# Depthwise convolution split between TensorE shift matmuls (24 taps) and direct VectorE taps (7 taps), with the evacuation moved to VectorE

A Trainium2 kernel in raw Bass, reviewed for correctness before it was run.

## The reference

~~~python
import math
import jax, jax.numpy as jnp
from jax import lax
import numpy as np
D_MODEL = 1024
BATCH = 1
SEQ = 512
DEPTH = 2
CONV_CH = D_MODEL // 2
CONV_WIDTH = 31
DIFF_HEADS = 4
DIFF_HEAD_DIM = (D_MODEL // 2) // DIFF_HEADS // 2
DIFF_QK = 2 * DIFF_HEADS * DIFF_HEAD_DIM
DIFF_V = DIFF_HEADS * 2 * DIFF_HEAD_DIM
ROPE_THETA = 500000.0
ROT_DIM = DIFF_HEAD_DIM // 4
GDN_HEADS = 4
GDN_HEAD_DIM = (D_MODEL // 2) // GDN_HEADS
GDN_W = GDN_HEADS * GDN_HEAD_DIM
GDN_CONV = 4
GDN_CHUNK = 64
FOX_HEADS = 4
FOX_HEAD_DIM = (D_MODEL // 2) // FOX_HEADS
FOX_W = FOX_HEADS * FOX_HEAD_DIM
Q_BLOCK = 128
D_FF = ((8 * D_MODEL + 3 * 256 - 1) // (3 * 256)) * 256
EVEN_IN = 2 * CONV_CH + 2 * DIFF_QK + DIFF_V
ODD_IN = 4 * GDN_W + 2 * GDN_HEADS + 3 * FOX_W + FOX_HEADS
MIX_W = CONV_CH + DIFF_V
kernel_name = 'hybrid_conformer_diffattn_gdn_fox'
def _split(t, sizes):
    return jnp.split(t, np.cumsum(sizes)[:-1].tolist(), axis=-1)
def rms_norm(x, w, eps=1e-6):
    xf = x.astype(jnp.float32)
    y = xf * lax.rsqrt(jnp.mean(xf * xf, axis=-1, keepdims=True) + eps)
    return (y * w.astype(jnp.float32)).astype(x.dtype)
def layer_norm(x, w, b, eps=1e-5):
    xf = x.astype(jnp.float32)
    mu = jnp.mean(xf, axis=-1, keepdims=True)
    xc = xf - mu
    var = jnp.mean(xc * xc, axis=-1, keepdims=True)
    return (xc * lax.rsqrt(var + eps) * w.astype(jnp.float32) + b.astype(jnp.float32)).astype(x.dtype)
def l2_normalize(x, eps=1e-6):
    xf = x.astype(jnp.float32)
    return xf * lax.rsqrt(jnp.sum(xf * xf, axis=-1, keepdims=True) + eps)
def causal_depthwise_conv(x, w):
    K, C = w.shape
    return lax.conv_general_dilated(
        x, w[:, None, :].astype(x.dtype), window_strides=(1,), padding=[(K - 1, 0)],
        dimension_numbers=('NWC', 'WIO', 'NWC'), feature_group_count=C)
def partial_rotary(x, pos):
    half = ROT_DIM // 2
    inv_freq = 1.0 / (ROPE_THETA ** (jnp.arange(half, dtype=jnp.float32) / half))
    ang = pos.astype(jnp.float32)[:, None] * inv_freq[None, :]
    cos = jnp.cos(ang)[None, :, None, :]
    sin = jnp.sin(ang)[None, :, None, :]
    x1 = x[..., :half].astype(jnp.float32)
    x2 = x[..., half:ROT_DIM].astype(jnp.float32)
    rot = jnp.concatenate([x1 * cos - x2 * sin, x2 * cos + x1 * sin], axis=-1)
    return jnp.concatenate([rot.astype(x.dtype), x[..., ROT_DIM:]], axis=-1)
def _block_mask(i, S):
    qpos = i * Q_BLOCK + jnp.arange(Q_BLOCK)
    return jnp.arange(S)[None, :] <= qpos[:, None]
def diff_attention(q, k, v, lam):
    B_, S, H2, Dh = q.shape
    H = H2 // 2
    nb = S // Q_BLOCK
    qb = q.reshape(B_, nb, Q_BLOCK, H2, Dh).transpose(1, 0, 3, 2, 4)
    scale = Dh ** -0.5
    def block(args):
        q_i, i = args
        s = jnp.einsum('bhqd,bkhd->bhqk', q_i, k).astype(jnp.float32) * scale
        s = jnp.where(_block_mask(i, S), s, -jnp.inf)
        p = jax.nn.softmax(s, axis=-1).reshape(B_, H, 2, Q_BLOCK, S)
        w = p[:, :, 0] - lam * p[:, :, 1]
        return jnp.einsum('bhqk,bkhe->bqhe', w.astype(v.dtype), v)
    o = lax.map(block, (qb, jnp.arange(nb)))
    return o.transpose(1, 0, 2, 3, 4).reshape(B_, S, H, 2 * Dh)
def forgetting_attention(q, k, v, log_f):
    B_, S, H, D = q.shape
    nb = S // Q_BLOCK
    c = jnp.cumsum(log_f, axis=1)
    qb = q.reshape(B_, nb, Q_BLOCK, H, D).transpose(1, 0, 3, 2, 4)
    cq = c.reshape(B_, nb, Q_BLOCK, H).transpose(1, 0, 3, 2)
    ck = c.transpose(0, 2, 1)
    scale = D ** -0.5
    def block(args):
        q_i, c_i, i = args
        s = jnp.einsum('bhqd,bkhd->bhqk', q_i, k).astype(jnp.float32) * scale
        s = s + c_i[..., None] - ck[:, :, None, :]
        s = jnp.where(_block_mask(i, S), s, -jnp.inf)
        p = jax.nn.softmax(s, axis=-1)
        return jnp.einsum('bhqk,bkhd->bqhd', p.astype(v.dtype), v)
    o = lax.map(block, (qb, cq, jnp.arange(nb)))
    return o.transpose(1, 0, 2, 3, 4).reshape(B_, S, H, D)
def gated_delta_rule(q, k, v, g, beta):
    f32 = jnp.float32
    B_, S, H, Dk = q.shape
    Dv = v.shape[-1]
    C = GDN_CHUNK
    nc = S // C
    def chunks(t):
        return t.astype(f32).reshape(B_, nc, C, H, -1).transpose(0, 3, 1, 2, 4)
    q = chunks(q) * (Dk ** -0.5)
    k = chunks(k)
    v = chunks(v)
    beta = chunks(beta[..., None])[..., 0]
    g = jnp.cumsum(chunks(g[..., None])[..., 0], axis=-1)
    idx = jnp.arange(C)
    causal = idx[:, None] >= idx[None, :]
    strict = idx[:, None] > idx[None, :]
    gdiff = g[..., :, None] - g[..., None, :]
    decay = jnp.where(causal, jnp.exp(jnp.where(causal, gdiff, 0.0)), 0.0)
    k_beta = k * beta[..., None]
    a_mat = jnp.where(strict, jnp.einsum('bhncd,bhned->bhnce', k_beta, k) * decay, 0.0)
    eye = jnp.eye(C, dtype=f32)
    t_inv = lax.linalg.triangular_solve(eye + a_mat, jnp.broadcast_to(eye, a_mat.shape),
                                        left_side=True, lower=True, unit_diagonal=True)
    u = jnp.einsum('bhnce,bhned->bhncd', t_inv, v * beta[..., None])
    w = jnp.einsum('bhnce,bhned->bhncd', t_inv, k_beta * jnp.exp(g)[..., None])
    qk = jnp.where(causal, jnp.einsum('bhncd,bhned->bhnce', q, k) * decay, 0.0)
    def step(state, xs):
        q_i, k_i, u_i, w_i, g_i, qk_i = xs
        v_new = u_i - jnp.einsum('bhcd,bhde->bhce', w_i, state)
        o_i = (jnp.einsum('bhcd,bhde->bhce', q_i * jnp.exp(g_i)[..., None], state)
               + jnp.einsum('bhce,bhed->bhcd', qk_i, v_new))
        g_last = g_i[..., -1:]
        state = (state * jnp.exp(g_last)[..., None]
                 + jnp.einsum('bhcd,bhce->bhde', k_i * jnp.exp(g_last - g_i)[..., None], v_new))
        return state, o_i
    xs = tuple(jnp.moveaxis(t, 2, 0) for t in (q, k, u, w, g, qk))
    state0 = jnp.zeros((B_, H, Dk, Dv), f32)
    _, o = lax.scan(step, state0, xs)
    return o.transpose(1, 0, 3, 2, 4).reshape(B_, S, H, Dv)
def even_mixer(h, pos, w_in, conv_w, conv_b, ln_w, ln_b, lq1, lk1, lq2, lk2, subln_w, lambda_init):
    B_, S, _ = h.shape
    a_val, a_gate, q, k, v = _split(h @ w_in, [CONV_CH, CONV_CH, DIFF_QK, DIFF_QK, DIFF_V])
    u = a_val * jax.nn.sigmoid(a_gate)
    u = causal_depthwise_conv(u, conv_w) + conv_b.astype(u.dtype)
    u = jax.nn.silu(layer_norm(u, ln_w, ln_b))
    q = partial_rotary(q.reshape(B_, S, 2 * DIFF_HEADS, DIFF_HEAD_DIM), pos)
    k = partial_rotary(k.reshape(B_, S, 2 * DIFF_HEADS, DIFF_HEAD_DIM), pos)
    v = v.reshape(B_, S, DIFF_HEADS, 2 * DIFF_HEAD_DIM)
    f32 = jnp.float32
    lam = (jnp.exp(jnp.sum(lq1.astype(f32) * lk1.astype(f32)))
           - jnp.exp(jnp.sum(lq2.astype(f32) * lk2.astype(f32))) + lambda_init)
    o = diff_attention(q, k, v, lam)
    o = rms_norm(o, subln_w) * (1.0 - lambda_init)
    return jnp.concatenate([u, o.reshape(B_, S, DIFF_V)], axis=-1)
def odd_mixer(h, sconv_w, w_in, a_log, dt_bias, gnorm_w, f_bias):
    B_, S, _ = h.shape
    f32 = jnp.float32
    qkv_c, z_c, b_c, a_c, q_d, k_d, v_d, f_d = _split(
        h @ w_in, [3 * GDN_W, GDN_W, GDN_HEADS, GDN_HEADS, FOX_W, FOX_W, FOX_W, FOX_HEADS])
    qkv_c = jax.nn.silu(causal_depthwise_conv(qkv_c, sconv_w))
    q_c, k_c, v_c = [t.reshape(B_, S, GDN_HEADS, GDN_HEAD_DIM) for t in _split(qkv_c, [GDN_W, GDN_W, GDN_W])]
    beta = jax.nn.sigmoid(b_c.astype(f32))
    g = -jnp.exp(a_log.astype(f32)) * jax.nn.softplus(a_c.astype(f32) + dt_bias.astype(f32))
    o_c = gated_delta_rule(l2_normalize(q_c), l2_normalize(k_c), v_c, g, beta).astype(h.dtype)
    o_c = rms_norm(o_c, gnorm_w) * jax.nn.silu(z_c.reshape(B_, S, GDN_HEADS, GDN_HEAD_DIM))
    log_f = jax.nn.log_sigmoid(f_d.astype(f32) + f_bias.astype(f32))
    o_d = forgetting_attention(q_d.reshape(B_, S, FOX_HEADS, FOX_HEAD_DIM),
                               k_d.reshape(B_, S, FOX_HEADS, FOX_HEAD_DIM),
                               v_d.reshape(B_, S, FOX_HEADS, FOX_HEAD_DIM), log_f)
    return jnp.concatenate([o_c.reshape(B_, S, GDN_W), o_d.reshape(B_, S, FOX_W)], axis=-1)
def setup_inputs(seed: int = 0) -> dict:
    key = jax.random.key(seed)
    ks = jax.random.split(key, 32)
    n_even = (DEPTH + 1) // 2
    n_odd = DEPTH // 2
    f32 = jnp.float32
    def nrm(k, shape, scale):
        return jax.random.normal(k, shape, f32) * scale
    dt = jnp.exp(jax.random.uniform(ks[17], (n_odd, GDN_HEADS), f32, math.log(1e-3), math.log(1e-1)))
    return {
        'x': nrm(ks[0], (BATCH, SEQ, D_MODEL), 1.0),
        'mix_norm_w': 1.0 + nrm(ks[1], (DEPTH, D_MODEL), 0.02),
        'ffn_norm_w': 1.0 + nrm(ks[2], (DEPTH, D_MODEL), 0.02),
        'final_norm_w': 1.0 + nrm(ks[3], (D_MODEL,), 0.02),
        'w_in_even': nrm(ks[4], (n_even, D_MODEL, EVEN_IN), D_MODEL ** -0.5),
        'conv_w': nrm(ks[5], (n_even, CONV_WIDTH, CONV_CH), CONV_WIDTH ** -0.5),
        'conv_b': nrm(ks[6], (n_even, CONV_CH), 0.02),
        'conv_ln_w': 1.0 + nrm(ks[7], (n_even, CONV_CH), 0.02),
        'conv_ln_b': nrm(ks[8], (n_even, CONV_CH), 0.02),
        'lambda_q1': nrm(ks[9], (n_even, DIFF_HEAD_DIM), 0.1),
        'lambda_k1': nrm(ks[10], (n_even, DIFF_HEAD_DIM), 0.1),
        'lambda_q2': nrm(ks[11], (n_even, DIFF_HEAD_DIM), 0.1),
        'lambda_k2': nrm(ks[12], (n_even, DIFF_HEAD_DIM), 0.1),
        'diff_subln_w': 1.0 + nrm(ks[13], (n_even, 2 * DIFF_HEAD_DIM), 0.02),
        'gdn_conv_w': nrm(ks[14], (n_odd, GDN_CONV, 3 * GDN_W), GDN_CONV ** -0.5),
        'w_in_odd': nrm(ks[15], (n_odd, D_MODEL, ODD_IN), D_MODEL ** -0.5),
        'gdn_a_log': jnp.log(jax.random.uniform(ks[16], (n_odd, GDN_HEADS), f32, 1.0, 16.0)),
        'gdn_dt_bias': dt + jnp.log(-jnp.expm1(-dt)),
        'gdn_norm_w': 1.0 + nrm(ks[18], (n_odd, GDN_HEAD_DIM), 0.02),
        'fox_forget_bias': nrm(ks[19], (n_odd, FOX_HEADS), 0.1),
        'w_out': nrm(ks[20], (DEPTH, MIX_W, D_MODEL), MIX_W ** -0.5),
        'w_gate': nrm(ks[21], (DEPTH, D_MODEL, D_FF), D_MODEL ** -0.5),
        'w_up': nrm(ks[22], (DEPTH, D_MODEL, D_FF), D_MODEL ** -0.5),
        'w_down': nrm(ks[23], (DEPTH, D_FF, D_MODEL), D_FF ** -0.5),
    }
def reference(x, mix_norm_w, ffn_norm_w, final_norm_w, w_in_even, conv_w, conv_b, conv_ln_w, conv_ln_b,
              lambda_q1, lambda_k1, lambda_q2, lambda_k2, diff_subln_w, gdn_conv_w, w_in_odd,
              gdn_a_log, gdn_dt_bias, gdn_norm_w, fox_forget_bias, w_out, w_gate, w_up, w_down):
    pos = jnp.arange(x.shape[1])
    for l in range(DEPTH):
        i = l // 2
        h = rms_norm(x, mix_norm_w[l])
        if l % 2 == 0:
            lambda_init = 0.8 - 0.6 * math.exp(-0.3 * l)
            y = even_mixer(h, pos, w_in_even[i], conv_w[i], conv_b[i], conv_ln_w[i], conv_ln_b[i],
                           lambda_q1[i], lambda_k1[i], lambda_q2[i], lambda_k2[i], diff_subln_w[i],
                           lambda_init)
        else:
            y = odd_mixer(h, gdn_conv_w[i], w_in_odd[i], gdn_a_log[i], gdn_dt_bias[i], gdn_norm_w[i],
                          fox_forget_bias[i])
        x = x + y @ w_out[l]
        h = rms_norm(x, ffn_norm_w[l])
        x = x + (jax.nn.silu(h @ w_gate[l]) * (h @ w_up[l])) @ w_down[l]
    return rms_norm(x, final_norm_w)
_drawn_inputs = setup_inputs
def setup_inputs(seed=0):
    import zlib
    import numpy as np
    out = dict(_drawn_inputs(seed))
    spreads = {}
    factors = {'ffn_norm_w': 3.038,
     'final_norm_w': 8.989,
     'conv_b': 2.944,
     'conv_ln_w': 5.114,
     'conv_ln_b': 6.334,
     'lambda_q1': 5.861,
     'lambda_k1': 8.0,
     'diff_subln_w': 4.659,
     'gdn_norm_w': 52.101,
     'fox_forget_bias': 31.203,
     'lambda_q2': 8.0,
     'lambda_k2': 8.0}
    for name, (base, spread) in spreads.items():
        noise = np.random.default_rng([zlib.crc32(name.encode()), seed]).standard_normal(out[name].shape)
        drawn = base * np.exp(spread * noise) if base else spread * noise
        out[name] = __import__('jax').numpy.asarray(drawn.astype(out[name].dtype))
    for name, factor in factors.items():
        out[name] = (out[name] * factor).astype(out[name].dtype)
    return out
~~~

## The kernel before

This version passed the check below.

Parts that the change does not touch are left out, as marked.

~~~python
import math
import numpy as np
import concourse.bass as bass
from concourse import mybir
P = 128
S = 512
D = 1024
NB = S // P
KD = D // P
FF = 2816
KF = FF // P
H = 4
TAPS, GTAPS = 31, 4
TILE = 1024
BIG = -1.0e30
T_IN0 = 0
T_OUT0 = T_IN0 + 20
T_GU0 = T_OUT0 + KD
T_DN0 = T_GU0 + 2 * KF
T_IN1 = T_DN0 + KF
T_OUT1 = T_IN1 + 29
T_GU1 = T_OUT1 + KD
T_DN1 = T_GU1 + 2 * KF
N_TILES = T_DN1 + KF
# ... lines 25 to 29 left out
E_OUT1 = E_IN1 + 28
E_GU1 = E_OUT1 + KD
E_DN1 = E_GU1 + 2 * KF
HEAD_TILE = 4
RING = 4
RAW = 2
FIRST = 4
WARM = 3
LAST_ADDED = 4
LATE = KF % RING
V_NORM = 0
V_CONVW = 40
V_CONVB = V_CONVW + 4 * TAPS + 4
V_LNW = V_CONVB + 4
V_LNB = V_LNW + 4
V_SUBLN = V_LNB + 4
V_GCONV = V_SUBLN + 1
V_GNORM = V_GCONV + 12 * GTAPS
V_LAM = V_GNORM + 1
V_STACK = V_LAM + 4
V_PICK = V_STACK + 32
V_SPLIT = V_PICK + 16
N_VEC = V_SPLIT + 4
PICK_CUM, PICK_K, PICK_Q, PICK_FORGET = 0, 4, 8, 12
GROUPS, SHIFTS, TAP_STEPS = 4, 4, 8
REPLICATE_AFTER = (13, 19, 23, 24)
UNROLLED = 28
PAD, REP = TAPS - 1, S + 4 * TAP_STEPS - 4
LAG = 6
LEVELS = [1, 2, 4, 8, 16, 32, 64]
def odd_tile(e):
    return T_IN1 + e + (1 if e >= HEAD_TILE else 0)
PE_STEPS, ACT_STEPS, DVE_STEPS, POOL_STEPS = 27, 19, 21, 3
STEP_T0, STEP_Z1, STEP_W, STEP_V, STEP_O, STEP_S, STEP_N, STEP_B = 3, 4, 21, 22, 23, 24, 25, 26
STEP_Z6 = STEP_Z1 + 15
SLOTS = (("g", 0, 0), ("g", 0, 1), ("q", 2), ("q", 3), ("g", 1, 0), ("g", 1, 1), ("q", 4), ("q", 5), ("c", 0), ("g", 2, 0), ("g", 2, 1),
         ("q", 6), ("q", 7), ("g", 3, 0), ("g", 3, 1), ("c", 1), ("c", 2), ("c", 3))
HEAD_SLOTS = (("q", 0), ("q", 1))
QK_TILE_1 = T_IN0 + 5
def slot_tile(n):
    return T_IN0 + 6 + n - sum(s[0] == "c" for s in SLOTS[:n])
def even_order():
    order = []
    order += [("v", 0), ("cw", 0), ("v", 1), ("cw", 1), ("v", 2), ("norm", 0), ("v", 3), ("norm_bc", 0), ("v_evac", 0), ("cw", 2)]
    order += [("qk", (0, part)) for part in range(4)] + [("qk_evac", 0), ("cw", 3)]
    order += [("qk", (1, 0)), ("qk", (1, 1)), ("rope", 0), ("qk", (1, 2)), ("qk", (1, 3)), ("qk_evac", 1)]
    for n, slot in enumerate(SLOTS):
        kind = slot[0]
        last = SLOTS[n - 1] if n else ("q", 1)
        after = [[], [], [], []]
        if last[0] == "q":
            after[0].append(("rope", last[1]))
        if last[0] == "g" and last[2] == 1:
            after[0].append(("gate", last[1]))
        if 3 <= n < 17:
            after[1].append(("diff_t", n - 3))
        if 2 <= n < 17:
            after[1].append(("diff_w", n - 2))
        if last[0] != "c":
            after[1].append(("lo", QK_TILE_1 + RING if not n else slot_tile(n - 1) + RING))
        if 1 <= n < 17:
            after[2].append(("diff_s", n - 1))
            after[3].append(("diff_m", n - 1))
        if n in (6, 10, 14):
            after[2].append(("diff_v", (n - 6) // 4))
        if n == 16:
            after[3] += [("sub_sum", 0), ("sub_ms", 0), ("sub_root", 0), ("sub_rec", 0)]
        if n == 17:
            after[0] += [("diff_t", 14), ("diff_w", 15), ("sub_bc", 0)]
            after[1] += [("sub_mul", 0), ("sub_bc", 1), ("sub_hi", 0)]
            after[2] += [("diff_t", 15), ("sub_mul", 1), ("sub_lo", 0), ("sub_hi", 1), ("sub_bc", 2)]
            after[3] += [("diff_v", 3), ("sub_mul", 2), ("sub_hi", 2), ("sub_lo", 1)]
        for part in range(4):
            if kind == "c":
                order.append(("conv", (slot[1], part)))
            elif kind == "q":
                order.append(("qk", (slot[1], part)))
            else:
                order.append(("val_gate", (n, part)))
            if part < 3 or n < 17:
                order += after[part]
        order.append({"c": ("conv_evac", slot[1]), "q": ("qk_evac", slot[1]), "g": ("gate_evac", n)}[kind])
        if kind == "c" and slot[1]:
            order.append(("ln_add", slot[1]))
        if slot == ("g", 3, 1):
            order.append(("replicate", 2))
        if slot == ("c", 1):
            order.append(("replicate", 3))
    order += after[3]
    order += [("sub_lo", 2), ("ln_sum", 0)] + [("ln_centre", c) for c in range(4)]
    order += [("out_heads", (0, 0, 2)), ("sub_sum", 1), ("out_heads", (0, 2, 3)), ("sub_ms", 1), ("sub_root", 1), ("sub_rec", 1),
              ("ln_sq_add", 1), ("ln_sq_add", 2), ("out_heads", (1, 0, 3)), ("ln_sq_add", 3), ("sub_bc", 3), ("sub_mul", 3), ("sub_hi", 3),
              ("sub_lo", 3), ("ln_var_sum", 0), ("out_heads", (2, 0, 3)), ("ln_var", 0), ("ln_root", 0), ("ln_rec", 0), ("ln_bc", 0),
              ("out_heads", (3, 0, 3))]
    order += [("out_heads", (n, 3, 4)) for n in range(4)]
    for c in range(4):
        order += [("ln_scale", c), ("conv_silu", c)]
        if c:
            order.append(("conv_lo", c - 1))
    return order + [("conv_lo", 3)]
PLAN = ("tktttktatbttattttbtatbtttatabtatbabatabtabtabtatbtabtabtabtatbeeooabeotbeeaoeoebooeeaobeoateebtoaeae"
        "oobaoboabaattbatbabtbatttttaeeoobeotttatebeooattbtteeooabteeooabteoteoeoaeeoaoeebaoeoteaeotbooaeetot"
# ... lines 132 to 135 left out
def odd_streams():
# ... lines 137 to 139 left out
    for e in range(12, 28):
        tiles += [("tile", (e, part)) for part in range(4)] + [("evac", e)]
        if e >= 24:
            tiles.append(("z_silu", e - 24))
    partial = [("out1", (n, k)) for n in range(RING) for k in range(H)]
    gated = [item for a in range(NB) for item in (("gy", a), ("gy_lo", a))]
    return {"a": gdn_steps(0), "b": gdn_steps(1), "e": fox(0), "o": fox(1), "t": tiles, "k": [("tok", 6), ("tok", 7)], "p": partial, "y": gated}
def odd_order():
    streams = {name: iter(items) for name, items in odd_streams().items()}
    order = [next(streams[name]) for name in PLAN]
    assert all(not list(left) for left in streams.values())
    return order
LAMBDA_INIT = 0.8 - 0.6 * math.exp(-0.3 * 0)
def shape_constants():
# ... lines 154 to 162 left out
    for b in LEVELS:
        parts.append(((row // (2 * b) == col // (2 * b)) & (row % (2 * b) < b) & (col % (2 * b) >= b)) * 1.0)
    const = np.concatenate(parts, axis=1).astype(np.float32)
    half = 8
    inv = (1.0 / (np.float32(500000.0) ** (np.arange(half, dtype=np.float32) / half))).astype(np.float32)
    ang = np.arange(S, dtype=np.float32)[:, None] * inv[None, :]
    cos, sin = np.cos(ang).astype(np.float32).T, np.sin(ang).astype(np.float32).T
    rc, rs, perm = np.ones((P, S)), np.zeros((P, S)), np.zeros((P, P))
    for p in range(P):
        q = p % 64
        if q < half:
            rc[p], rs[p], perm[p + half, p] = cos[q], -sin[q], 1.0
        elif q < 2 * half:
            rc[p], rs[p], perm[p - half, p] = cos[q - half], sin[q - half], 1.0
    rope = np.concatenate([rc, rs, perm], axis=1).astype(np.float32)
    return const, rope
def build(nc, x_d, w_d, vec_d, row_d, const_d, rope_d, out_d):
    f32, f32r, i32, bf16 = mybir.dt.float32, mybir.dt.float32r, mybir.dt.int32, mybir.dt.bfloat16
    ALU, ACT, AX = mybir.AluOpType, mybir.ActivationFunctionType, mybir.AxisListType
    DH = 128
    SC_FOX = float(DH) ** -0.5
    SC_DIFF = 0.125
# ... lines 185 to 207 left out
    TOP = 229344
# ... lines 209 to 271 left out
    FT, _ = at("FT", [2, NB, P], f32, at_z + 2 * S * 4)
# ... lines 273 to 291 left out
    PS = nc.alloc_psum_tensor("PS", [P, 8, S], f32)
# ... lines 293 to 303 left out
    def fox_out(h, m):
        return AA[:, h, m] if h < H - 1 else last_fox[:, m]
    def vcol(n):
        return vec[:, n:n + 1]
    def conv_bank(c):
        return 2 + SLOTS.index(("c", c)) % 2
    sems = {}
    def sem(name):
        if name not in sems:
            sems[name] = nc.alloc_semaphore(name)
# ... lines 314 to 323 left out
    X_PART = (0, 1, 2, 2, 3, 3, 4, 4)
# ... lines 325 to 338 left out
    UNITS = [(h, i) for h in range(H) for i in range(NB)]
    FINAL = 4
    QK_BANK = [4, 5] + [2 + n % 2 for n, s in enumerate(SLOTS) if s[0] == "q"]
    QK_TILE = [T_IN0 + 4, T_IN0 + 5] + [slot_tile(n) for n, s in enumerate(SLOTS) if s[0] == "q"]
    DIFF_T, DIFF_V = 0, 1
    SUB_BANK, SUB_STAT = (5, 4, 5, 7), (4, 6)
    LN_MEAN, LN_VAR, LN_BC = 4, 5, 4
    SUB_COLS = ((0, 12), (12, 16))
    ROWS_BANK = 7
    TOK_BANK = (4, 5, 4, 5, 4, 5, 6, 7)
# ... lines 349 to 351 left out
    def _(sp):
# ... lines 353 to 368 left out
        def replicate(c):
            sp.wait_ge(sem("gated"), c + 1)
            if c == 1:
                sp.wait_ge(sem("conv_mm"), 1)
            elif c >= 2:
                sp.wait_ge(tile_used, T_OUT0)
            dst = replicas[c]
            for sh in range(SHIFTS):
                for g in range(GROUPS if c < 2 else GROUPS // 2):
                    sp.dma_start(dst[32 * sh:32 * sh + 32, g], ub[c % 2][32 * g:32 * g + 32, sh:sh + REP]).then_inc(sem(f"replicated{c}"), 16)
        for t in range(FIRST, UNROLLED):
            sp.wait_ge(hi_ready[raw_before(t) % RING], slot_round(raw_before(t)))
# ... lines 381 to 387 left out
        with sp.Fori(UNROLLED // RING, N_TILES // RING) as r:
            for j in range(RING):
# ... lines 390 to 393 left out
                src = w_d[bass.ds(r * RING + j, 1)].rearrange("a p c -> (a p) c")
                sp.dma_start(raw[:, j % RAW], src).then_inc(raw_loaded[j % RAW], 16)
        for t in range(N_TILES // RING * RING, N_TILES):
            sp.wait_ge(hi_ready[(t - RAW) % RING], slot_round(t - RAW))
# ... lines 398 to 434 left out
    def _(act):
# ... lines 436 to 443 left out
        def feed_hi_(s, n):
            nc.scalar.activation(HH[:, n, 0], xT[:, n], ACT.Copy, scale=vcol(V_NORM + KD * s + n)).then_inc(feed_hi, 1)
        def feed_square(s, n):
            if n >= 4 and (s < FINAL or n - 4 <= LAST_ADDED):
# ... lines 448 to 501 left out
        def diff_exp(u):
            n = (u % NB + 1) * P
            for m in range(2):
# ... lines 505 to 507 left out
                nc.scalar.activation(pbuf[:, u % 2, m, 0:n], PS[:, 4 + 2 * (u % 2) + m, 0:n], ACT.Exp,
                                     bias=amax[:, u % 2, m:m + 1],
                                     accum_out=asum[:, u % 2, m:m + 1]).then_inc(sem("diff_exp"), 1)
        def wt_copy(u, sem_t, sem_c, dst, bank, sem_pv):
# ... lines 512 to 514 left out
                act.wait_ge(sem(sem_pv), h - 1)
            nc.scalar.activation(dst[:, h % 2, 0:i + 1, blk(i)],
                                 PS[:, bank, 0:(i + 1) * P].rearrange("p (j c) -> p j c", c=P),
                                 ACT.Copy).then_inc(sem(sem_c), 1)
        for kind, a in even_order():
            if kind == "qk" and a == (0, 0):
                act.wait_ge(sem("masks_loaded"), 16)
                nc.scalar.activation(mask16[:, 0], ident, ACT.Copy).then_inc(sem("mask16"), 1)
                nc.scalar.activation(mask16[:, 1], cmask, ACT.Copy).then_inc(sem("mask16"), 1)
            if kind == "v":
                hi(a + RING)
            elif kind == "norm":
                norm_root(0)
            elif kind == "v_evac":
                act.wait_ge(sem("lam_sum"), 1)
                nc.scalar.activation(lam[:, 4:6], PS[:, 6, 0:2], ACT.Exp).then_inc(sem("lam_exp"), 1)
            elif kind == "qk_evac":
                hi(QK_TILE[a] + RING)
            elif kind == "gate_evac":
                c, m = SLOTS[a][1:]
                hi(slot_tile(a) + RING)
                if m:
                    act.wait_ge(evacuated, slot_tile(a) + 1)
                    nc.scalar.activation(sqb[:, c % 2], sqb[:, c % 2], ACT.Sigmoid).then_inc(sem("gate_sig"), 1)
            elif kind == "conv_evac":
                act.wait_ge(sem("conv_mm"), a + 1)
                nc.scalar.activation(cacc[:, a], PS[:, conv_bank(a)], ACT.Identity, bias=vcol(V_CONVB + a)).then_inc(sem("conv_done"), 1)
            elif kind == "replicate":
                act.wait_ge(sem("gated"), a + 1)
                act.wait_ge(tile_used, T_OUT0)
                for sh in range(SHIFTS):
                    for g in range(GROUPS // 2, GROUPS):
                        nc.scalar.dma_start(replicas[a][32 * sh:32 * sh + 32, g], ub[a % 2][32 * g:32 * g + 32, sh:sh + REP]).then_inc(sem(f"replicated{a}"), 16)
            elif kind == "diff_m":
                diff_exp(a)
            elif kind == "diff_t":
                wt_copy(a, "diff_t", "diff_wt", WT, DIFF_T, "diff_pv")
            elif kind == "diff_v":
                act.wait_ge(sem("diff_pv"), a + 1)
                nc.scalar.activation(oT[:, a], PS[:, DIFF_V], ACT.Copy)
                nc.scalar.activation(osq[:, a], PS[:, DIFF_V], ACT.Square).then_inc(sem("diff_osq"), 1)
            elif kind == "ln_centre":
                act.wait_ge(sem("ln_centred"), a + 1)
                nc.scalar.activation(lnsq[:, a], cacc[:, a], ACT.Square).then_inc(sem("ln_sq"), 1)
            elif kind == "ln_root":
                act.wait_ge(sem("ln_var"), 1)
                nc.scalar.activation(lst[:, 4:8], lst[:, 4:8], ACT.Sqrt).then_inc(sem("ln_root"), 1)
            elif kind == "conv_silu":
                act.wait_ge(sem("ln_scaled"), a + 1)
                nc.scalar.activation(ytmp[:, a], cacc[:, a], ACT.Silu, bias=vcol(V_LNB + a),
                                     scale=vcol(V_LNW + a)).then_inc(sem("y_tmp"), 1)
                act.wait_ge(sem("y_tmp"), a + 1)
                nc.scalar.activation(AA[:, 4 + a, 0], ytmp[:, a], ACT.Copy).then_inc(sem("y_hi"), 1)
# ... lines 568 to 591 left out
        for e in range(12):
# ... lines 593 to 600 left out
            act.wait_ge(evacuated, E_IN1 + e + 1)
            nc.scalar.activation(hbuf[:, e % 2], cin[:, 0:S], ACT.Copy, scale=vcol(V_GCONV + GTAPS * e)).then_inc(sem("first_tap"), 1)
            if e == 11:
                tok_copy(5)
# ... lines 605 to 633 left out
        def gdn(i, k):
            st, j = i % 2, i // 2
            X, Y = 4 + 2 * st, 5 + 2 * st
# ... lines 637 to 714 left out
    def _(dve):
        V = nc.vector
# ... lines 717 to 725 left out
        def add_square(s, n):
# ... lines 727 to 729 left out
            if n == 1:
                if s:
                    dve.wait_ge(norm_sum, s)
                V.tensor_tensor(ssq[:], squares[:, 0], squares[:, 1], ALU.add).then_inc(ssq_done, 1)
            else:
                dve.wait_ge(ssq_done, 7 * s + n - 1)
                V.tensor_tensor(ssq[:], ssq[:], squares[:, n % 4], ALU.add).then_inc(ssq_done, 1)
        def norm_rstd_tokens(s, sums):
            dve.wait_ge(norm_sum, s + 1)
            V.tensor_scalar(nst[:], sums, 1.0 / D, 1e-6, ALU.mult, ALU.add).then_inc(norm_ms, 1)
            dve.wait_ge(norm_sqrt, s + 1)
            V.reciprocal(rtok[:], nst[:]).then_inc(norm_tok, 1)
# ... lines 742 to 750 left out
        def residual(n, e, bank):
            V.tensor_tensor(xT[:, n], xT[:, n], PS[:, bank], ALU.add).then_inc(evacuated, 1)
            dve.wait_ge(evacuated, e + 1)
        def ffn(s, tg, eg, last):
# ... lines 755 to 831 left out
        def rope_finish(j):
# ... lines 833 to 837 left out
            dve.wait_ge(sem("rope_sin"), j + 1)
            V.tensor_tensor(dst, dst, sqb[:, j % 2], ALU.add).then_inc(sem("qk_ready"), 1)
        def diff_max(u):
            n = (u % NB + 1) * P
# ... lines 842 to 844 left out
        def diff_combine(u):
# ... lines 846 to 852 left out
            V.scalar_tensor_tensor(wbuf[:, u % 2, 0:n], pbuf[:, u % 2, 1, 0:n], arec[:, u % 2, 1:2],
                                   pbuf[:, u % 2, 0, 0:n], ALU.mult, ALU.add).then_inc(sem("diff_w"), 1)
        def y_lo(k, chunk, src):
            dve.wait_ge(sem("y_hi"), k)
            V.tensor_tensor(AA[:, chunk, 1], src, AA[:, chunk, 0].bitcast(f32), ALU.subtract).then_inc(y_ready, 1)
        def filter_weights(c):
            some = slice(GROUPS * TAP_STEPS * c, GROUPS * TAP_STEPS * (c + 1))
            n = GROUPS * TAP_STEPS
            w = vec[:, V_CONVW + some.start:V_CONVW + some.stop]
            V.tensor_tensor(cw[:, some], vec[:, V_STACK:V_STACK + 32].unsqueeze(1).broadcast_to([P, n, 32]),
                            w.unsqueeze(2).broadcast_to([P, n, 32]), ALU.mult).then_inc(sem("filter"), 1)
        for kind, a in even_order():
# ... lines 865 to 872 left out
            elif kind == "v_evac":
                dve.wait_ge(sem("lam_exp"), 1)
                link(V.tensor_tensor(lam[:, 6:7], lam[:, 5:6], lam[:, 4:5], ALU.subtract))
                link(V.tensor_scalar(lam[:, 7:8], lam[:, 6:7], -LAMBDA_INIT, None, ALU.add))
                dve.wait_ge(tile_used, 4)
                for b in range(NB):
                    V.tensor_scalar(vtk[:, b], PS[:, b], rtok[:, b:b + 1], None, ALU.mult).then_inc(evacuated, 1)
            elif kind == "qk_evac":
                dve.wait_ge(tile_used, QK_TILE[a] + 1)
                if a >= 2:
                    dve.wait_ge(sem("gated"), {2: 1, 3: 1, 4: 2, 5: 2, 6: 3, 7: 3}[a])
                    dve.wait_ge(sem("qk_ready"), a - 1)
                V.scalar_tensor_tensor(hbuf[:, a % 2], PS[:, QK_BANK[a]], 1.0 if a % 2 else SC_DIFF, rstd[:],
                                       ALU.mult, ALU.mult).then_inc(evacuated, 1)
                if a == 0:
                    lo(QK_TILE[a] + RING)
            elif kind == "lo":
                lo(a)
            elif kind == "gate_evac":
                c, m = SLOTS[a][1:]
                dve.wait_ge(tile_used, slot_tile(a) + 1)
                if c:
                    dve.wait_ge(sem("gated"), c)
                dve.wait_ge(sem("qk_ready"), (2, 4, 6, 8)[c])
                V.tensor_tensor((hbuf, sqb)[m][:, c % 2], PS[:, 2 + a % 2], rstd[:], ALU.mult).then_inc(evacuated, 1)
            elif kind == "gate":
                dve.wait_ge(sem("gate_sig"), a + 1)
                if a < 2:
                    dve.wait_ge(sem("pad_zero"), 4)
                else:
                    dve.wait_ge(sem(f"replicated{a - 2}"), 16 * SHIFTS * GROUPS)
                V.tensor_tensor(ub[a % 2][:, PAD:PAD + S], hbuf[:, a % 2], sqb[:, a % 2], ALU.mult).then_inc(sem("gated"), 1)
            elif kind == "rope":
                rope_finish(a)
            elif kind == "diff_m":
                diff_max(a)
            elif kind == "diff_w":
                diff_combine(a)
            elif kind == "ln_add":
                dve.wait_ge(sem("conv_done"), a + 1)
                if a == 1:
                    dve.wait_ge(sem("conv_mm"), 2)
                else:
                    dve.wait_ge(sem("ln_added"), a - 1)
                V.tensor_tensor(ln_total[:], cacc[:, 0] if a == 1 else ln_total[:], cacc[:, a], ALU.add).then_inc(sem("ln_added"), 1)
            elif kind == "ln_sq_add":
                dve.wait_ge(sem("ln_sq"), a + 1)
                if a > 1:
                    dve.wait_ge(sem("ln_sq_added"), a - 1)
                V.tensor_tensor(lnsq[:, 0], lnsq[:, 0], lnsq[:, a], ALU.add).then_inc(sem("ln_sq_added"), 1)
            elif kind == "ln_centre":
                dve.wait_ge(sem("ln_mean_mm"), 1)
                V.scalar_tensor_tensor(cacc[:, a], PS[:, LN_MEAN], -1.0 / 512, cacc[:, a], ALU.mult, ALU.add).then_inc(sem("ln_centred"), 1)
            elif kind == "ln_var":
                dve.wait_ge(sem("ln_var_mm"), 1)
                V.tensor_scalar(lst[:, 4:8], PS[:, LN_VAR, 0:4], 1.0 / 512, 1e-5, ALU.mult, ALU.add).then_inc(sem("ln_var"), 1)
            elif kind == "ln_rec":
                dve.wait_ge(sem("ln_root"), 1)
                V.reciprocal(lst[:, 4:8], lst[:, 4:8]).then_inc(sem("ln_rstd"), 1)
            elif kind == "ln_scale":
                dve.wait_ge(sem("ln_rstd_bc"), 1)
                V.tensor_tensor(cacc[:, a], cacc[:, a], PS[:, LN_BC], ALU.mult).then_inc(sem("ln_scaled"), 1)
            elif kind == "conv_lo":
                y_lo(5 + a, 4 + a, ytmp[:, a])
            elif kind == "sub_ms":
                g = slice(*SUB_COLS[a])
                dve.wait_ge(sem("stat_mm"), a + 1)
                V.tensor_scalar(ost[:, 0, g], PS[:, SUB_STAT[a], g], 1.0 / P, 1e-6, ALU.mult, ALU.add).then_inc(sem("stat_ms"), 1)
                if a == 0:
                    link(V.tensor_scalar(subw[:], vcol(V_SUBLN), 1.0 - LAMBDA_INIT, None, ALU.mult))
            elif kind == "sub_rec":
                g = slice(*SUB_COLS[a])
# ... lines 945 to 958 left out
        def gates_1():
# ... lines 960 to 962 left out
            dve.wait_ge(sem("gate_tmp"), 2)
            V.tensor_tensor(z8[:, :, 0:4], baf[:, :, 4:8], srow[:, 4:8].unsqueeze(1).broadcast_to([P, NB, 4]), ALU.add)
            link(V.scalar_tensor_tensor(z8[:, :, 4:8], baf[:, :, 8:12], -1.0, srow[:, 8:12].unsqueeze(1).broadcast_to([P, NB, 4]),
                                        ALU.mult, ALU.subtract))
            V.scalar_tensor_tensor(e8[:], z8[:], -1.0, z8[:], ALU.mult, ALU.min).then_inc(sem("gate_args"), 1)
        def gates_2():
            dve.wait_ge(sem("gate_exp"), 3)
            V.tensor_scalar(e8[:], e8[:], 1.0, None, ALU.add).then_inc(sem("gate_one"), 1)
            link(V.tensor_scalar(beta[:], beta[:], 1.0, None, ALU.add))
            link(V.reciprocal(beta[:], beta[:]))
        def gates_3():
            dve.wait_ge(sem("gate_ln"), 1)
            link(V.scalar_tensor_tensor(sp8[:], z8[:], 0.0, e8[:], ALU.max, ALU.add))
            link(V.scalar_tensor_tensor(gtok[:], sp8[:, :, 0:4], -1.0, expa[:].unsqueeze(1).broadcast_to([P, NB, 4]),
                                        ALU.mult, ALU.mult))
# ... lines 978 to 999 left out
        for e in range(12):
# ... lines 1001 to 1012 left out
            for k in range(1, GTAPS):
                ins = V.scalar_tensor_tensor(hbuf[:, e % 2], cin[:, k:k + S], vcol(V_GCONV + GTAPS * e + k), hbuf[:, e % 2],
                                             ALU.mult, ALU.add)
                if k < GTAPS - 1:
                    link(ins)
# ... lines 1018 to 1028 left out
            if e == 9:
                gates_4()
                dve.wait_ge(sem("l2_mm"), 8)
                V.tensor_scalar(l2s[:].rearrange("p a b -> p (a b)"), PS[:, 7, 0:32], 1e-6, None, ALU.add).then_inc(sem("l2_ms"), 1)
            if e == 10:
                delta_scalars()
        def gdn(i, k):
            st, j = i % 2, i // 2
            X, Y = 4 + 2 * st, 5 + 2 * st
# ... lines 1038 to 1043 left out
            if k == 0:
# ... lines 1045 to 1051 left out
                dve.wait_ge(mine, base + 2)
                V.scalar_tensor_tensor(decay, decay, 0.0, over_heads(dmask), ALU.min, ALU.add).then_inc(mine, 1)
            elif k == 1:
                product(1)
# ... lines 1056 to 1075 left out
            elif k == STEP_S:
# ... lines 1077 to 1079 left out
                dve.wait_ge(mine, base + 17)
                V.tensor_tensor(St_b, St_b, hd(Y), ALU.add).then_inc(mine, 1)
            elif k == STEP_N:
                product(k)
                some = slice(4 * i, 4 * i + 4)
                V.tensor_scalar(ost[:, 0, some], PS[:, X, 0:4], 1.0 / P, 1e-6, ALU.mult, ALU.add).then_inc(mine, 1)
                dve.wait_ge(gdn_act[st], j * ACT_STEPS + 19)
                V.reciprocal(ost[:, 1, some], ost[:, 0, some]).then_inc(mine, 1)
            elif k == STEP_B:
                product(k)
                V.scalar_tensor_tensor(qT[:, :, blk(i)], qT[:, :, blk(i)], vcol(V_GNORM), hd(Y), ALU.mult, ALU.mult).then_inc(mine, 1)
        def fox_max(u):
            dve.wait_ge(sem("fox_s"), u + 1)
# ... lines 1093 to 1143 left out
        for n in range(KD):
            V.scalar_tensor_tensor(outT[:, n], xT[:, n], vcol(V_NORM + KD * FINAL + n), PS[:, 4], ALU.mult, ALU.mult).then_inc(sem("out_ready"), 1)
    @block.tensor
    def _(pe):
        def mm(out, lhsT, rhs, start=True, stop=True):
            return nc.tensor.matmul(out, lhsT, rhs, start=start, stop=stop)
        def product(out, w, x, start, stop):
            mm(out, w[0], x[0], start, False)
            mm(out, w[0], x[1], False, False)
            return mm(out, w[1], x[0], False, stop)
        def wpair(slot, cols):
            return wring[:, slot, 0, cols], wring[:, slot, 1, cols]
        def arrived(t):
            pe.wait_ge(hi_ready[t % RING], slot_round(t))
            pe.wait_ge(lo_ready[t % RING], slot_round(t))
        def stationary(t, e, src, feed=None):
            arrived(t)
            if e >= 4:
# ... lines 1162 to 1167 left out
        def moving(t0, j, e0):
# ... lines 1169 to 1176 left out
            last.then_inc(tile_used, 1)
        def token_sum(out, src, start=True, stop=True):
            return mm(out, src, ones[:, 0:1], start, stop)
        def spread(out, col):
            return mm(out, col.to_broadcast([P, P]), ident)
# ... lines 1182 to 1191 left out
        def diff_scores(u):
# ... lines 1193 to 1203 left out
            last.then_inc(sem("diff_s"), 1)
        def transpose_w(u, src, bank):
            h, i = UNITS[u]
            for j in range(i + 1):
                last = nc.tensor.transpose(PS[:, bank, blk(j)], src[:, u % 2, blk(j)], ident)
            return last
        def weighted_values(h, wt, v, bank):
# ... lines 1211 to 1213 left out
        def bank_free(n):
# ... lines 1215 to 1222 left out
            else:
                pe.wait_ge(sem("conv_done"), before[1] + 1)
        def tile_part(t, bank, part):
            for k in (2 * part, 2 * part + 1):
# ... lines 1227 to 1232 left out
        for kind, a in even_order():
# ... lines 1234 to 1254 left out
            elif kind == "qk":
                j, part = a
                if part == 0:
                    arrived(QK_TILE[j])
                    if j >= 2:
                        bank_free(SLOTS.index(("q", j)))
                tile_part(QK_TILE[j], QK_BANK[j], part)
            elif kind == "val_gate":
                n, part = a
                if part == 0:
                    arrived(slot_tile(n))
                    bank_free(n)
                tile_part(slot_tile(n), 2 + n % 2, part)
            elif kind == "conv":
                c, part = a
                if part == 0:
                    bank_free(SLOTS.index(("c", c)))
                    pe.wait_ge(sem("filter"), c + 1)
                    pe.wait_ge(sem(f"replicated{c}"), 16 * SHIFTS * GROUPS)
                src = replicas[c]
                for r in (2 * part, 2 * part + 1):
                    for g in range(GROUPS):
                        last = mm(PS[32 * g:32 * g + 32, conv_bank(c)], cw[:, (GROUPS * c + g) * TAP_STEPS + r], src[:, g, 4 * r:4 * r + S],
                                  r == 0, r == TAP_STEPS - 1)
                if part == 3:
                    last.then_inc(sem("conv_mm"), 1)
            elif kind == "rope":
                pe.wait_ge(rope_loaded, 16)
                pe.wait_ge(evacuated, QK_TILE[a] + 1)
                mm(PS[:, QK_BANK[a]], rope[:, 2 * S:], hbuf[:, a % 2]).then_inc(sem("rope_mm"), 1)
            elif kind == "diff_s":
                if a == 0:
                    pe.wait_ge(sem("mask16"), 2)
                if a % NB == 0:
                    pe.wait_ge(sem("qk_ready"), 2 * (a // NB) + 2)
                diff_scores(a)
            elif kind == "diff_t":
                pe.wait_ge(sem("diff_w"), a + 1)
                if a:
                    pe.wait_ge(sem("diff_wt"), a)
                transpose_w(a, wbuf, DIFF_T).then_inc(sem("diff_t"), 1)
            elif kind == "diff_v":
                pe.wait_ge(sem("diff_wt"), NB * (a + 1))
                if a:
                    pe.wait_ge(sem("diff_osq"), a)
                weighted_values(a, WT, vtk, DIFF_V).then_inc(sem("diff_pv"), 1)
            elif kind == "ln_sum":
                pe.wait_ge(sem("ln_added"), 3)
                pe.wait_ge(sem("y_scaled"), 2)
# ... lines 1304 to 1352 left out
        def ffn(s, tg, eg, norm):
# ... lines 1354 to 1359 left out
            with pe.Fori(1, KF // 2) as r:
                for j in range(RING):
                    t = tg + j
                    slot = t % RING
                    pe.wait_ge(hi_ready[slot], r + slot_round(t))
                    pe.wait_ge(lo_ready[slot], r + slot_round(t))
                    pe.wait_ge(evacuated, r * RING + (eg + j - 3))
                    for k in range(KD):
                        last = product(PS[:, j], wpair(slot, blk(k)), (HH[:, k, 0], HH[:, k, 1]), k == 0, k == KD - 1)
                    last.then_inc(tile_used, 1)
            td = tg + 2 * KF
# ... lines 1371 to 1467 left out
        def gdn(i, k):
            st, j = i % 2, i // 2
            X, Y = 4 + 2 * st, 5 + 2 * st
# ... lines 1471 to 1632 left out
def kernel(x, mix_norm_w, ffn_norm_w, final_norm_w, w_in_even, conv_w, conv_b, conv_ln_w, conv_ln_b,
# ... lines 1634 to 1638 left out
    def chunks(w):
        k, n = w.shape
        return w.reshape(k // P, P, n // P, P).transpose(2, 1, 0, 3).reshape(n // P, P, k // P * P)
    def movers(w):
        return w.reshape(4, 2, P, S).transpose(0, 2, 1, 3).reshape(4, P, 2 * S)
    def ffn_tiles(l):
        gu = np.stack([chunks(f(w_gate)[l]), chunks(f(w_up)[l])], axis=1)
        return [gu.reshape(2 * KF, P, TILE), f(w_down)[l].reshape(KF, P, TILE)]
    we, wo = f(w_in_even)[0], f(w_in_odd)[0]
    heads = np.zeros((D, P), np.float32)
    heads[:, 0:8], heads[:, 8:12] = wo[:, 2048:2056], wo[:, 3592:3596]
    heads = chunks(heads)
    val_gate = np.stack([chunks(we[:, 0:512]), chunks(we[:, 512:1024])], axis=1)
    query_key = np.stack([chunks(we[:, 1024:1536]), chunks(we[:, 1536:2048])], axis=1).reshape(8, P, TILE)
    mixed = [query_key[s[1]] if s[0] == "q" else val_gate[s[1], s[2]] for s in HEAD_SLOTS + SLOTS if s[0] != "c"]
    fox_pairs = np.stack([chunks(wo[:, 2056:2568]), chunks(wo[:, 2568:3080])], axis=1).reshape(8, P, TILE)
    stream = np.ascontiguousarray(np.concatenate(
        [movers(we[:, 2048:2560]), np.stack(mixed), chunks(f(w_out)[0])] + ffn_tiles(0)
        + [chunks(wo[:, 0:512]), heads, chunks(wo[:, 512:1536]), movers(wo[:, 3080:3592]), fox_pairs, chunks(wo[:, 1536:2048]),
           chunks(f(w_out)[1])] + ffn_tiles(1)))
    assert stream.shape == (N_TILES, P, TILE)
    def cols(v):
        v = f(v)
        v = v.reshape(v.shape[0] // P, P, -1)
        return v.transpose(1, 0, 2).reshape(P, -1)
    norms = [cols(w) for w in (f(mix_norm_w)[0], f(ffn_norm_w)[0], f(mix_norm_w)[1], f(ffn_norm_w)[1], f(final_norm_w))]
    lams = np.zeros((P, 4), np.float32)
    for n, v in enumerate((lambda_q1, lambda_k1, lambda_q2, lambda_k2)):
        lams[0:64, n] = f(v)[0]
    taps = np.zeros((SHIFTS * TAP_STEPS, 512), np.float32)
    taps[0:TAPS] = f(conv_w)[0]
    taps = taps.reshape(TAP_STEPS, SHIFTS, 4 * GROUPS, 32).transpose(1, 3, 2, 0).reshape(P, 4 * GROUPS * TAP_STEPS)
    kind, block, head = np.arange(P) % 64 // 16, np.arange(P) % 16 // 4, np.arange(P) % 4
    place = np.arange(4)
    pick = [(kind == n)[:, None] * (block[:, None] == place) for n in (0, 2, 3)] + [-1.0 * (kind == 1)[:, None] * (head[:, None] == place)]
    pick = np.concatenate(pick, axis=1).astype(np.float32)
    split = np.where((kind == 1)[:, None], block[:, None] == place, head[:, None] == place).astype(np.float32)
    vecs = np.ascontiguousarray(np.concatenate(
        norms + [taps, cols(f(conv_b)[0]), cols(f(conv_ln_w)[0]), cols(f(conv_ln_b)[0]),
                 cols(f(diff_subln_w)[0]), cols(f(gdn_conv_w)[0].T), cols(f(gdn_norm_w)[0]), lams, np.tile(np.eye(32, dtype=np.float32), (SHIFTS, 1)), pick, split], axis=1))
    assert vecs.shape == (P, N_VEC)
    row = np.concatenate([f(gdn_a_log)[0], f(gdn_dt_bias)[0], f(fox_forget_bias)[0]]).reshape(1, 12)
    xt = np.ascontiguousarray(f(x)[0].T.reshape(KD, P, S).transpose(1, 0, 2))
    const, rope = shape_constants()
    nc = bacc.Bacc("TRN2", target_bir_lowering=False, num_devices=1)
    f32 = mybir.dt.float32
    arrays = {"x_t": xt, "w_stream": stream, "vectors": vecs, "row": row,
              "shape_const": const, "rope_const": rope}
    args = [nc.dram_tensor(n, a.shape, f32, kind="ExternalInput").ap() for n, a in arrays.items()]
    out = nc.dram_tensor("out_t", (P, KD, S), f32, kind="ExternalOutput").ap()
    build(nc, *args, out)
    r = run_bass_kernel_spmd(nc, [arrays], core_ids=[0])
    got = r.results[0]["out_t"]
    return np.ascontiguousarray(got.transpose(2, 1, 0).reshape(1, S, D))
~~~

## The change

The 31-tap causal convolution spends eight matmul steps of four shifts on each channel chunk. This version cuts that to six steps, which cover taps 0 to 23. VectorE applies the last seven taps straight from `ub`, accumulating in `cacc` with the bias folded into the first one. The direct taps are spread over the slots by `TAP_SLOTS`, and `conv_evac` becomes a VectorE add of the PSUM result to `cacc`, which shortens the TensorE stream and frees ScalarE.

~~~diff
--- before.py
+++ after.py
@@ -50,9 +50,13 @@
 V_PICK = V_STACK + 32
 V_SPLIT = V_PICK + 16
 N_VEC = V_SPLIT + 4
 PICK_CUM, PICK_K, PICK_Q, PICK_FORGET = 0, 4, 8, 12
-GROUPS, SHIFTS, TAP_STEPS = 4, 4, 8
+GROUPS, SHIFTS, TAP_STEPS = 4, 4, 6
+FIRST_DIRECT = SHIFTS * TAP_STEPS
+DIRECT = TAPS - FIRST_DIRECT
+V_DIRECT = V_CONVW + 4 * GROUPS * TAP_STEPS
+TAP_SLOTS = ((3, 4, 5, 6, 7, 8, 8), (9, 10, 11, 12, 13, 14, 14), (12, 13, 14, 15, 15, 16, 16), (16, 16, 16, 17, 17, 17, 17))
 REPLICATE_AFTER = (13, 19, 23, 24)
 UNROLLED = 28
 PAD, REP = TAPS - 1, S + 4 * TAP_STEPS - 4
 LAG = 6
@@ -98,11 +102,15 @@
             after[0] += [("diff_t", 14), ("diff_w", 15), ("sub_bc", 0)]
             after[1] += [("sub_mul", 0), ("sub_bc", 1), ("sub_hi", 0)]
             after[2] += [("diff_t", 15), ("sub_mul", 1), ("sub_lo", 0), ("sub_hi", 1), ("sub_bc", 2)]
             after[3] += [("diff_v", 3), ("sub_mul", 2), ("sub_hi", 2), ("sub_lo", 1)]
+        taps = [("tap", (c, k)) for c in range(4) for k in range(DIRECT) if TAP_SLOTS[c][k] == n]
+        for part in range(4):
+            after[part] += taps[part::4]
         for part in range(4):
             if kind == "c":
-                order.append(("conv", (slot[1], part)))
+                if part < TAP_STEPS // 2:
+                    order.append(("conv", (slot[1], part)))
             elif kind == "q":
                 order.append(("qk", (slot[1], part)))
             else:
                 order.append(("val_gate", (n, part)))
@@ -535,11 +543,8 @@
                 hi(slot_tile(a) + RING)
                 if m:
                     act.wait_ge(evacuated, slot_tile(a) + 1)
                     nc.scalar.activation(sqb[:, c % 2], sqb[:, c % 2], ACT.Sigmoid).then_inc(sem("gate_sig"), 1)
-            elif kind == "conv_evac":
-                act.wait_ge(sem("conv_mm"), a + 1)
-                nc.scalar.activation(cacc[:, a], PS[:, conv_bank(a)], ACT.Identity, bias=vcol(V_CONVB + a)).then_inc(sem("conv_done"), 1)
             elif kind == "replicate":
                 act.wait_ge(sem("gated"), a + 1)
                 act.wait_ge(tile_used, T_OUT0)
                 for sh in range(SHIFTS):
@@ -907,8 +912,22 @@
             elif kind == "diff_m":
                 diff_max(a)
             elif kind == "diff_w":
                 diff_combine(a)
+            elif kind == "tap":
+                c, k = a
+                src = ub[c % 2][:, FIRST_DIRECT + k:FIRST_DIRECT + k + S]
+                weight = vcol(V_DIRECT + DIRECT * c + k)
+                if k == 0:
+                    dve.wait_ge(sem("gated"), c + 1)
+                    V.tensor_scalar(cacc[:, c], src, weight, vcol(V_CONVB + c), ALU.mult, ALU.add).then_inc(sem(f"direct{c}"), 1)
+                else:
+                    dve.wait_ge(sem(f"direct{c}"), k)
+                    V.scalar_tensor_tensor(cacc[:, c], src, weight, cacc[:, c], ALU.mult, ALU.add).then_inc(sem(f"direct{c}"), 1)
+            elif kind == "conv_evac":
+                dve.wait_ge(sem("conv_mm"), a + 1)
+                dve.wait_ge(sem(f"direct{a}"), DIRECT)
+                V.tensor_tensor(cacc[:, a], cacc[:, a], PS[:, conv_bank(a)], ALU.add).then_inc(sem("conv_done"), 1)
             elif kind == "ln_add":
                 dve.wait_ge(sem("conv_done"), a + 1)
                 if a == 1:
                     dve.wait_ge(sem("conv_mm"), 2)
@@ -1275,9 +1294,9 @@
                 for r in (2 * part, 2 * part + 1):
                     for g in range(GROUPS):
                         last = mm(PS[32 * g:32 * g + 32, conv_bank(c)], cw[:, (GROUPS * c + g) * TAP_STEPS + r], src[:, g, 4 * r:4 * r + S],
                                   r == 0, r == TAP_STEPS - 1)
-                if part == 3:
+                if part == TAP_STEPS // 2 - 1:
                     last.then_inc(sem("conv_mm"), 1)
             elif kind == "rope":
                 pe.wait_ge(rope_loaded, 16)
                 pe.wait_ge(evacuated, QK_TILE[a] + 1)
@@ -1665,17 +1684,19 @@
     lams = np.zeros((P, 4), np.float32)
     for n, v in enumerate((lambda_q1, lambda_k1, lambda_q2, lambda_k2)):
         lams[0:64, n] = f(v)[0]
     taps = np.zeros((SHIFTS * TAP_STEPS, 512), np.float32)
-    taps[0:TAPS] = f(conv_w)[0]
+    taps[:] = f(conv_w)[0][0:FIRST_DIRECT]
+    direct = f(conv_w)[0][FIRST_DIRECT:].T.reshape(4, P, DIRECT).transpose(1, 0, 2).reshape(P, 4 * DIRECT)
+    direct = np.concatenate([direct, np.zeros((P, V_CONVB - V_DIRECT - 4 * DIRECT), np.float32)], axis=1)
     taps = taps.reshape(TAP_STEPS, SHIFTS, 4 * GROUPS, 32).transpose(1, 3, 2, 0).reshape(P, 4 * GROUPS * TAP_STEPS)
     kind, block, head = np.arange(P) % 64 // 16, np.arange(P) % 16 // 4, np.arange(P) % 4
     place = np.arange(4)
     pick = [(kind == n)[:, None] * (block[:, None] == place) for n in (0, 2, 3)] + [-1.0 * (kind == 1)[:, None] * (head[:, None] == place)]
     pick = np.concatenate(pick, axis=1).astype(np.float32)
     split = np.where((kind == 1)[:, None], block[:, None] == place, head[:, None] == place).astype(np.float32)
     vecs = np.ascontiguousarray(np.concatenate(
-        norms + [taps, cols(f(conv_b)[0]), cols(f(conv_ln_w)[0]), cols(f(conv_ln_b)[0]),
+        norms + [taps, direct, cols(f(conv_b)[0]), cols(f(conv_ln_w)[0]), cols(f(conv_ln_b)[0]),
                  cols(f(diff_subln_w)[0]), cols(f(gdn_conv_w)[0].T), cols(f(gdn_norm_w)[0]), lams, np.tile(np.eye(32, dtype=np.float32), (SHIFTS, 1)), pick, split], axis=1))
     assert vecs.shape == (P, N_VEC)
     row = np.concatenate([f(gdn_a_log)[0], f(gdn_dt_bias)[0], f(fox_forget_bias)[0]]).reshape(1, 12)
     xt = np.ascontiguousarray(f(x)[0].T.reshape(KD, P, S).transpose(1, 0, 2))
~~~

## The check

The check is the build for the chip, then a run in the instruction-level simulator with its race detector on. The run must end, and the outputs must be finite and agree with the reference within bounds. The ways it can end:

A. it passes
B. a data race: two accesses to the same memory (SBUF, PSUM or DRAM) that nothing orders, a PSUM bank conflict among them
C. a semaphore race: a wait that different increments can meet, or an increment or clear that is not ordered with a wait and can change what the wait sees
D. deadlock or hang: instructions wait on each other for ever, whether the build finds the cycle, the simulator stops, or the run times out
E. NaN or inf turns up in an output or on the way
F. wrong values: finite, but they differ from the reference by more than the check allows
G. a read of memory that was never written or still holds another tile's data, or an access out of bounds
H. the build refuses the kernel: no space, an operand or instruction that the hardware rules do not allow, or a check of the builder such as low-precision accumulation
I. the chip stops the program with an error

## The review, before the run

**Order of the direct taps on VectorE (least trusted).** VectorE walks `even_order()` in one linear loop. Tap k>0 does `dve.wait_ge(sem(f"direct{c}"), k)`, and only VectorE increments `direct{c}`, once per tap. Each chunk's taps must therefore appear in the order k=0..6, all before that chunk's `conv_evac`. Within a slot they are dealt out by `after[part] += taps[part::4]`, which keeps list order only while a slot holds at most four taps.

Count per slot from `TAP_SLOTS`:
- Slots 3 to 7, 9 to 11 and 13 (and others like them) hold one or two taps, in order.
- Slot 8 holds (0,5),(0,6). Slot 12 holds (1,3),(2,0). Slot 14 holds (1,5),(1,6),(2,2). Slot 15 holds (2,3),(2,4). All are in order.
- Slot 16 holds five: (2,5),(2,6),(3,0),(3,1),(3,2). The stride-4 slices are part 0 = (2,5),(3,2); part 1 = (2,6); part 2 = (3,0); part 3 = (3,1).

So VectorE meets tap (3,2) first of chunk 3. It waits for `direct3` >= 2 while the semaphore is 0. The two increments belong to (3,0) and (3,1), which stand behind the wait in the same queue. VectorE never moves again.

The other engines then drain to a stop. TensorE passes `conv` 2 and reaches `diff_t` 14 in slot 17. That needs `diff_w` >= 15, which stuck VectorE was to supply.

**Second fault of the same kind in slot 17.** Its taps are (3,3) to (3,6), so (3,6) goes to `after[3]`. For n=17 the guard `if part < 3 or n < 17` skips that list. It is emitted by `order += after[3]` after the loop, behind `("conv_evac", 3)`. That evacuation waits for `direct3` >= `DIRECT` = 7, and at most six increments can precede it. Repairing slot 16 alone would still hang here.

**Chunks 0 to 2.** Their taps are ordered and complete before their evacuations. Seven increments meet the wait for 7.

**Reuse of `ub`.** Gate 2 (slot 11) rewrites `ub[0]` after `conv_evac` 0 (slot 8), which waited for `direct0` >= 7. Gate 3 (slot 15) rewrites `ub[1]` before `conv_evac` 1. However, its `gate_sig` wait goes through the ScalarE wait on `evacuated` from slot 14's `gate_evac`. That instruction follows tap (1,6) in the VectorE queue. This is safe.

**Taps against gates.** Gates fall in slots 2, 6, 11 and 15, and first taps in 3, 9, 12 and 16. Tap 0 also waits for `gated` >= c+1. The pad columns are covered by the `pad_zero` wait in the gate.

**Matmul side.** Parts 0 to 2 cover r=0..5 with start at 0 and stop at 5. `conv_mm` fires at part 2. The last window ends at 20+512 = 532 = `REP`, and the replica source ends at 3+532 = 535, inside 542.

**PSUM bank.** `conv_done` now comes from VectorE after it reads the bank, and `bank_free` still waits for it. No bank is released early.

**Host layout.** `V_DIRECT` = 40+96 = 136, plus 28 direct columns and 4 of padding, gives `V_CONVB` = 168. `N_VEC` is unchanged. The `direct` reshape yields column 7c+k per partition, matching `V_DIRECT + DIRECT * c + k`. Tap 24+k reads `ub` from column 24+k, which is the right causal offset.

**Numerics.** The bias is added once, in tap 0, and the evacuation adds the PSUM sum. This is correct as arithmetic.

**Open point.** `cacc` is now first written in slot 3 instead of slot 8. Its placement is in omitted lines, so an overlap with older data cannot be excluded.

Chances: A 2%, B 3%, C 0.5%, D 92%, E 0.5%, F 0.5%, G 0.5%, H 0.5%, I 0.5%.

Forecast: D

## The result

The version deadlocked.

~~~text
DeadlockException: Deadlock detected!
simulate(): machine quiescent with 21 timeline(s) still parked — deadlock:
  core 0 I-1952: parked on SemWait { wait: SyncWait { sync_type: semaphore, id: 221, ant_name: Some("direct3"), wait_mode: sem_ge_imm, wait_value: Some(2), wait_reg: None }, receive_overhead_ns: 7 }
  core 0 I-1954: parked on DeviceAcquire { device: Engine { engine: DVE, component: WAIT_STAGE }, role: OTHER, parts: DeviceParts { mask: 65535, mode: 0 } }
  core 0 I-1956: parked on DeviceAcquire { device: Engine { engine: DVE, component: WAIT_STAGE }, role: OTHER, parts: DeviceParts { mask: 65535, mode: 0 } }
  core 0 I-1958: parked on DeviceAcquire { device: Engine { engine: DVE, component: WAIT_STAGE }, role: OTHER, parts: DeviceParts { mask: 65535, mode: 0 } }
  core 0 I-1960: parked on DeviceAcquire { device: Engine { engine: DVE, component: WAIT_STAGE }, role: OTHER, parts: DeviceParts { mask: 65535, mode: 0 } }
  core 0 I-264: parked on SemWait { wait: SyncWait { sync_type: semaphore, id: 121, ant_name: Some("hi_ready0"), wait_mode: sem_ge_imm, wait_value: Some(7), wait_reg: None }, receive_overhead_ns: 0 }
  core 0 I-342: parked on SemWait { wait: SyncWait { sync_type: semaphore, id: 130, ant_name: Some("evacuated"), wait_mode: sem_ge_imm, wait_value: Some(80), wait_reg: None }, receive_overhead_ns: 35 }
  core 0 I-344: parked on DeviceAcquire { device: Engine { engine: Pool, component: WAIT_STAGE }, role: OTHER, parts: DeviceParts { mask: 65535, mode: 0 } }
  core 0 I-346: parked on DeviceAcquire { device: Engine { engine: Pool, component: WAIT_STAGE }, role: OTHER, parts: DeviceParts { mask: 65535, mode: 0 } }
  core 0 I-348: parked on DeviceAcquire { device: Engine { engine: Pool, component: WAIT_STAGE }, role: OTHER, parts: DeviceParts { mask: 65535, mode: 0 } }
  core 0 I-350: parked on DeviceAcquire { device: Engine { engine: Pool, component: WAIT_STAGE }, role: OTHER, parts: DeviceParts { mask: 65535, mode: 0 } }
  core 0 I-352: parked on DeviceAcquire { device: Engine { engine: Pool, component: WAIT_STAGE }, role: OTHER, parts: DeviceParts { mask: 65535, mode: 0 } }
  core 0 I-354: parked on DeviceAcquire { device: Engine { engine: Pool, component: WAIT_STAGE }, role: OTHER, parts: DeviceParts { mask: 65535, mode: 0 } }
  core 0 I-356: parked on DeviceAcquire { device: Engine { engine: Pool, component: WAIT_STAGE }, role: OTHER, parts: DeviceParts { mask: 65535, mode: 0 } }
  core 0 I-358: parked on DeviceAcquire { device: Engine { engine: Pool, component: WAIT_STAGE }, role: OTHER, parts: DeviceParts { mask: 65535, mode: 0 } }
[cut]
~~~

## The repair

A later version passed the same check. Against the failing version:

~~~diff
--- before.py
+++ after.py
@@ -98,20 +98,20 @@
             after[2].append(("diff_v", (n - 6) // 4))
         if n == 16:
             after[3] += [("sub_sum", 0), ("sub_ms", 0), ("sub_root", 0), ("sub_rec", 0)]
         if n == 17:
             after[0] += [("diff_t", 14), ("diff_w", 15), ("sub_bc", 0)]
             after[1] += [("sub_mul", 0), ("sub_bc", 1), ("sub_hi", 0)]
             after[2] += [("diff_t", 15), ("sub_mul", 1), ("sub_lo", 0), ("sub_hi", 1), ("sub_bc", 2)]
             after[3] += [("diff_v", 3), ("sub_mul", 2), ("sub_hi", 2), ("sub_lo", 1)]
         taps = [("tap", (c, k)) for c in range(4) for k in range(DIRECT) if TAP_SLOTS[c][k] == n]
-        for part in range(4):
-            after[part] += taps[part::4]
+        for part in range(3):
+            after[part] += taps[part * len(taps) // 3:(part + 1) * len(taps) // 3]
         for part in range(4):
             if kind == "c":
                 if part < TAP_STEPS // 2:
                     order.append(("conv", (slot[1], part)))
             elif kind == "q":
                 order.append(("qk", (slot[1], part)))
             else:
                 order.append(("val_gate", (n, part)))
             if part < 3 or n < 17:
~~~

## Why

**The fault.** Two lines build the schedule of the direct taps. `taps = [("tap", (c, k)) for c in range(4) for k in range(DIRECT) if TAP_SLOTS[c][k] == n]` lists a slot's taps in the right order. `after[part] += taps[part::4]` then deals them out with a stride of four. VectorE issues in the order of `even_order()`, and each tap with k>0 first does `dve.wait_ge(sem(f"direct{c}"), k)`. Only the tap branch on VectorE increments `direct{c}`, so a tap issued before its predecessors can never be satisfied.

**The arithmetic.** `TAP_SLOTS` puts five taps in slot 16: (2,5), (2,6), (3,0), (3,1), (3,2). The stride-four slices give:
- part 0: (2,5) and (3,2)
- part 1: (2,6)
- part 2: (3,0)
- part 3: (3,1)

In code order the first tap of chunk 3 that VectorE meets is therefore (3,2). It is the waiter, and it needs `direct3` at 2. The holders of the two increments, (3,0) and (3,1), come later in the same queue, in parts 2 and 3. At that moment `direct3` is 0.

The first parked instruction the tool lists is this wait: I-1952 on `direct3` with `wait_value: Some(2)`. The only other kind of wait on `direct3` is the evacuation's, and it asks for 7. So value 2 belongs to tap (3,2) alone. I-1954 to I-1960, parked on the DVE `WAIT_STAGE`, fit the instructions queued behind it.

The waits on `hi_ready0` for 7 and on `evacuated` for 80 are best read as consequences, since VectorE can supply no more increments. The message is cut, and some of the waits in TensorE's code are left out. It is therefore not settled where TensorE stopped.

**A second fault behind the first.** Slot 17 holds (3,3) to (3,6), and the stride puts (3,6) in `after[3]`. For n=17 the guard `if part < 3 or n < 17` skips that list. It is appended only after the loop, behind `("conv_evac", 3)`. That evacuation waits for `direct3` at `DIRECT`, which is 7, and only six taps precede it. This run never got that far, so this hang is derived from the code and was not run.

**The repair.** `for part in range(3):` and the contiguous slice `taps[part * len(taps) // 3:(part + 1) * len(taps) // 3]` cure both faults at the source. No wait was dropped or lowered.
- Slot 16 becomes (2,5); then (2,6) and (3,0); then (3,1) and (3,2).
- Slot 17 becomes (3,3); then (3,4); then (3,5) and (3,6). All four come before `conv_evac` 3.

Both halves are needed (variants not run). Contiguous slices over four parts would leave (3,6) in `after[3]` of slot 17. A stride of three would put (3,1) before (3,0) in slot 16.

The repair contains nothing else. Its pass also shows that the rest of the change is accepted as it stands: six matmul steps, the evacuation on VectorE, the host layout, and the earlier first write of `cacc`.

## On a chip

It would hang on a chip too: the wait precedes its only increments in one engine's queue. The Trainium skill's TensorE page ("TensorE: Matmul & The Clock Gate") says VectorE's queue is strictly first-in, first-out, so (3,0) and (3,1) could not overtake. This rests on that page and the code; no chip run is shown.

## The review in hindsight

The review was right, and the first parked wait in the tool's message matches its prediction to the value: `direct3`, wait 2. The deciding step was to expand `taps[part::4]` slot by slot and to notice that it "keeps list order only while a slot holds at most four taps". It then applied this to the five taps of slot 16. It also found the late (3,6) in slot 17, which the repair's change to three parts addresses.

One statement goes further than the evidence. "TensorE passes `conv` 2 and reaches `diff_t` 14 in slot 17" depends on waits in omitted lines, and the cut message does not confirm it. The forecast did not need it. The open point about where `cacc` lies is closed by the repaired version, which still writes `cacc` first in slot 3 and passed with the race detector on.

## What to carry to other kernels

When a generated schedule feeds one in-order engine and its items wait on increments from earlier items of the same engine, expand the generator and check that every predecessor comes first. A strided slice such as `taps[part::4]` keeps list order only while each slice has at most one item; contiguous slices keep it when they do not overlap and are emitted in order. Check also that every bucket is emitted before the consumer that counts its items, above all in the last trip, where special cases move a bucket.
